# Hybrid sequence block with SSD, LRU and retention branches, then gated FFN

A Trainium2 kernel in Tile, and a series of changes to it. Each change is traced through the code, then its result is given.

The kernel records its operations in a `Plan` as buffers, readers, writers and priorities. It then list-schedules them over five queues and emits them under `tc.manual_schedule()`, taking each buffer's tile just before the operation that first writes it. Large projections run as a `Quad`: seven Strassen-type products on split F32R operands, accumulated in the PSUM banks "x", "y" and "z" and combined into four half outputs handed to `use(s, half, ...)`. `s` picks one of two strips of 128 channels and `half` one of two blocks of 512 tokens. Short causal convolutions carry the last three columns of half 0 to half 1 through the SBUF tile `halo`. `sum_sq` forms RMS sums on TensorE in four PSUM columns, one for each 128 tokens.

## The inputs

The reference program's inputs, by name, type and shape:

~~~text
x: float32 [1, 1024, 1024]
norm_mix: float32 [1, 1024]
w_in: float32 [1, 1024, 10768]
ssd_conv_w: float32 [1, 4, 1536]
ssd_conv_b: float32 [1, 1536]
ssd_dt_bias: float32 [1, 16]
ssd_a_log: float32 [1, 16]
ssd_d: float32 [1, 16]
ssd_norm: float32 [1, 1024]
lru_conv_w: float32 [1, 4, 1024]
lru_conv_b: float32 [1, 1024]
lru_w_a: float32 [1, 4, 256, 256]
lru_b_a: float32 [1, 1024]
lru_w_i: float32 [1, 4, 256, 256]
lru_b_i: float32 [1, 1024]
lru_lambda: float32 [1, 1024]
w_branch: float32 [1, 3, 1024, 1024]
w_o: float32 [1, 1024, 1024]
norm_ffn: float32 [1, 1024]
ffn_w_in: float32 [1, 1024, 6144]
ffn_conv_w: float32 [1, 3, 3072]
ffn_conv_b: float32 [1, 3072]
ffn_w_out: float32 [1, 3072, 1024]
norm_final: float32 [1024]
~~~

## The kernel

This version passes the check below. Parts that the changes do not touch are left out, as marked.

~~~python
import heapq
import numpy as np
import concourse.bass as bass
import concourse.tile as tile
from concourse import mybir
F32 = mybir.dt.float32
F32R = mybir.dt.float32r
AF = mybir.ActivationFunctionType
ALU = mybir.AluOpType
PSUM = bass.MemoryType.PSUM
DRAM = bass.MemoryType.DRAM
P = 128
T = 1024
D = 1024
KT = D // P
H = 512
NF = 24
EPS = 1e-6
W = H + 4
O = 4
SLOTS = {
    "E": 8,
# ... lines 23 to 30 left out
PSUMS = ("pd", "pc", "ch", "ps")
TABLES = {AF.Exp: "exp", AF.Sigmoid: "sig", AF.Tanh: "sig", AF.Silu: "silu",
          AF.Gelu_apprx_tanh: "gelu", AF.Sqrt: "sqrt", AF.Ln: "ln"}
class Buf:
    def __init__(self, name, tag, shape, dt):
        self.name, self.tag, self.shape, self.dt = name, tag, list(shape), dt
        self.t = None
        self.ops = 0
        self.writer = None
        self.readers = []
        self.slot = None
# ... lines 42 to 44 left out
class Plan:
    def __init__(self):
        self.ops = []
        self.queues = {}
    def buf(self, name, tag, shape=(P, W), dt=F32):
        return Buf(name, tag, shape, dt)
# ... lines 51 to 77 left out
    SWAP = 5.0
    LAG = {"PE": 0.2, "ACT": 0.16, "DVE": 0.14, "POOL": 0.1, "DMA": 0.0}
    def lag(self, a, engs):
        if a == "PE" and "PE" in engs:
            return 0.0
        return self.LAG[a] + (0.12 if "PE" in engs else 0.0)
    def schedule(self, slots):
# ... lines 85 to 101 left out
        def offer(o):
            for e in o.engs:
                heapq.heappush(ready[e], (o.prio, o.idx))
# ... lines 105 to 109 left out
        while events:
# ... lines 111 to 129 left out
            for e in engines:
# ... lines 131 to 133 left out
                while ready[e]:
# ... lines 135 to 138 left out
                    need = {}
                    ok = not (port > t and (e == "POOL" or (e == "DVE" and o.lock)))
                    for b in o.alloc:
                        k = need.get(b.tag, 0)
                        q = self.queues[b.tag]
                        if len(free[b.tag]) <= k or q[head[b.tag] + k] is not b:
                            ok = False
                            break
                        need[b.tag] = k + 1
# ... lines 148 to 161 left out
                    if item[0] > pick[0][0] + 4.0:
                        break
                if e == "DVE" and pick and pick[1].lock and "POOL" in pick[1].engs and busy["POOL"] <= t:
                    keep = []
                    while ready[e] and ready[e][0][0] < pick[0][0] + self.SWAP:
                        item = heapq.heappop(ready[e])
                        o = ops[item[1]]
                        if o.eng is not None:
                            continue
                        keep.append(item)
                        if not o.lock and not o.alloc:
                            keep.pop()
                            keep.append(pick[0])
# ... lines 175 to 187 left out
                dur = o.engs[e]
                if e == "ACT" and o.table is not None and o.table != table:
                    dur += 1.3
                    table = o.table
                o.eng, o.start, o.end = e, t, t + dur
                if e == "POOL" or (e == "DVE" and o.lock):
                    port = t + dur
                busy[e] = t + dur
                if e == "DMA":
                    o.end = t + dur + 2.15
                heapq.heappush(done, (o.end, o.idx, o))
                heapq.heappush(events, o.end)
                heapq.heappush(events, busy[e])
        assert n_done == len(ops), [
            (o.idx, o.engs, [b.name for b in o.bufs]) for o in ops if o.eng is None][:5]
        return sorted(ops, key=lambda o: (o.start, o.idx))
def fap(ap, n):
    return ap
class K:
    def __init__(self, tc, ins, out):
        self.tc, self.nc, self.i, self.out = tc, tc.nc, ins, out
        self.pl = Plan()
        self.now = 0.0
        self.nconv = 0
    def act(self, out, in_, func=AF.Copy, r=(), w=(), n=H, prio=None, scale=None, bias=None):
        kw = {}
        dur = 0.093 + 0.000833 * n
        def fn(e):
            kw = {}
            if scale is not None:
                kw["scale"] = scale() if callable(scale) else scale
            if bias is not None:
                kw["bias"] = bias() if callable(bias) else bias
            e.activation(out(), in_(), func, **kw)
        dur += 0.093 * ((scale is not None and callable(scale)) + (bias is not None))
        return self.pl.op({"ACT": dur}, fn, r, w, self.now if prio is None else prio, TABLES.get(func))
    def vec(self, fn, r, w, n=H, prio=None, pool=False, fast=False, dur=None):
        d = dur if dur else 0.07 + (0.00055 if fast else 0.00105) * n
        engs = {"DVE": d}
        if pool and not any(b.tag in PSUMS for b in list(r) + list(w)):
            engs["POOL"] = 0.15 + 0.0021 * n
        return self.pl.op(engs, fn, r, w, self.now if prio is None else prio)
    def gps(self, fn, r, w, n=H, prio=None):
        return self.pl.op({"POOL": 0.15 + 0.0021 * n}, fn, r, w, self.now if prio is None else prio)
    def pe(self, fn, dur, r, w, prio=None):
        return self.pl.op({"PE": dur}, fn, r, w, self.now if prio is None else prio)
    def dma(self, out, in_, r, w, kb=256, prio=None):
        self.pl.op({"DMA": max(0.46, kb / 360.0)}, lambda e: e.dma_start(out(), in_()), r, w,
                   self.now if prio is None else prio)
    def E(self, name, tag="E"):
        return self.pl.buf(name, tag)
    def R(self, name, tag, n=H):
        return self.pl.buf(name, tag, (P, n), F32R)
    def PS(self, name, tag="pc"):
        return self.pl.buf(name, tag, (P, H))
    def dram(self, name):
        b = self.pl.buf(name, None)
        b.t = self.dpool.tile([P, H], F32, name=name)
        return b
    def store(self, d, src, prio=None):
        self.dma(lambda: d.t, lambda: src.t[:, O:], [src], [d], prio=prio)
    def load(self, name, tag, d, prio=None):
        b = self.E(name, tag)
        self.dma(lambda: b.t[:, O:], lambda: d.t, [d], [b], prio=prio)
        return b
    def load_in(self, name, tag, ap, prio=None):
        b = self.E(name, tag)
        n = 1
        for s in ap.shape[1:]:
            n *= s
        assert n <= H
        self.dma(lambda: b.t[:, O : O + n], lambda: ap, [], [b], kb=n / 2, prio=prio)
        return b
    OPS = ("B11", "T2", "T1", "T3", "B21", "T4", "B22")
    def build_set(self, raws, order, name, prio):
        res = {}
        def split(key, p, b, pr):
            h = self.R(f"{name}{key}h{p}", f"{key}h{p}")
            l = self.R(f"{name}{key}l{p}", f"{key}l{p}")
            self.act(lambda: h.t, lambda: b.t[:, O:], r=[b], w=[h], prio=pr)
            self.vec(lambda e: e.tensor_tensor(l.t, b.t[:, O:], h.t.bitcast(F32), ALU.subtract),
                     [b, h], [l], pool=True, prio=pr)
            res[key, p] = (h, l)
        def sub(out, a, b, pr):
            self.vec(lambda e: e.tensor_tensor(out.t[:, O:], a.t[:, O:], b.t[:, O:], ALU.subtract),
                     [a, b], [out], pool=True, prio=pr)
        for n, p in enumerate(order):
            if callable(raws):
                (b11, b12), (b21, b22) = raws(p)
# ... lines 277 to 292 left out
    QT = 84 * 0.2135
    PROD = {1: ("A11", "B11", "x"), 6: ("S2", "T2", "y"), 2: ("A12", "B21", "x"), 7: ("S3", "T3", "y"),
            5: ("S1", "T1", "z"), 4: ("A22", "T4", "y"), 3: ("S4", "B22", "z")}
    ALL = (1, 5, 6, 2, 7, 4, 3)
    class Quad:
        def __init__(q, k, src, bset, order, name, use, tag="E"):
            q.k, q.src, q.bset, q.order, q.name, q.use, q.tag = k, src, bset, order, name, use, tag
            q.raw, q.sums, q.A, q.ps, q.e, q.done = {}, {}, {}, {}, {}, set()
        def load(q, t, strips):
            for s in strips:
                b = q.k.pl.buf(f"wr{s}_{q.name}{len(q.done)}", "WR", (P, KT * P))
                q.k.dma(lambda b=b: b.t, lambda s=s: q.src[:, s * KT * P : (s + 1) * KT * P], [], [b], kb=512,
                        prio=t - 22.0 + 0.1 * s)
                q.raw[s] = b
            q.sums, q.A = {}, {}
        def block(q, key):
            b, h = q.raw[int(key[1]) - 1], int(key[2]) - 1
            return b, (lambda: b.t[:, h * H : (h + 1) * H])
        SUMS = {"S1": ("A21", "A22", ALU.add), "S2": ("S1", "A11", ALU.subtract),
                "S3": ("A11", "A21", ALU.subtract), "S4": ("A12", "S2", ALU.subtract)}
        def operand(q, key, t):
            if key[0] == "A":
                return q.block(key)
            if key not in q.sums:
                x, y, op = q.SUMS[key]
                (a, aap), (b, bap) = q.operand(x, t), q.operand(y, t)
                if key == "S3":
                    s = q.k.PS(f"{q.name}{key}_{len(q.done)}", "ps")
                elif key == "S1":
                    s = q.k.PS(f"{q.name}{key}_{len(q.done)}", "ch")
                else:
                    s = a if key == "S2" else b
# ... lines 325 to 327 left out
        def prep(q, prods, t, step):
            for n, j in enumerate(prods):
                key = q.k.PROD[j][0]
                pr = t + n * step - 14.0
                b, ap = q.operand(key, pr)
                h = q.k.R(f"{q.name}{key}h", "AH")
                l = q.k.R(f"{q.name}{key}l", "AL")
                q.k.act(lambda h=h: h.t, ap, r=[b], w=[h], prio=pr)
                q.k.vec(lambda e, l=l, ap=ap, h=h: e.tensor_tensor(l.t, ap(), h.t.bitcast(F32), ALU.subtract),
                        [b, h], [l], pool=True, prio=pr)
                q.A[j] = (h, l)
        def comb(q, out, a, bank, pr):
            ps = q.ps[bank]
            q.k.vec(lambda e: e.tensor_tensor(out.t[:, O:], a.t[:, O:], ps.t, ALU.add), [a, ps], [out], prio=pr)
        def run(q, prods, t, step):
            k = q.k
            for n, j in enumerate(prods):
# ... lines 345 to 347 left out
                if start:
                    q.ps[bank] = k.PS(f"{bank}_{q.name}", "pd")
                ps = q.ps[bank]
                ah, al = q.A[j]
                for m, p in enumerate(q.order):
                    bh, bl = q.bset[bop, p]
                    def fn(e, m=m, p=p, bh=bh, bl=bl, ah=ah, al=al, ps=ps, start=start):
                        c = slice(p * P, (p + 1) * P)
                        kw = dict(skip_group_check=True)
                        e.matmul(ps.t, ah.t[:, c], bh.t, start=(start and m == 0), stop=False, **kw)
                        e.matmul(ps.t, ah.t[:, c], bl.t, start=False, stop=False, **kw)
                        e.matmul(ps.t, al.t[:, c], bh.t, start=False, stop=(m == 3), **kw)
                    k.pe(fn, 3 * 0.2145, [ah, al, bh, bl], [ps], prio=pr + 0.01 * m)
                q.done.add(j)
                k.now = end
                sb = lambda j: (lambda b=q.e[j]: b.t[:, O:])
                if j in (1, 6, 7):
                    o = q.e[{1: 1, 6: 2, 7: 3}[j]] = k.E(f"e{j}_{q.name}", q.tag)
                if j == 1:
                    k.act(lambda o=o: o.t[:, O:], lambda ps=ps: ps.t, r=[ps], w=[o], prio=end)
                elif j == 2:
                    q.use(0, 0, ps, lambda ps=ps: ps.t, True)
                elif j in (6, 7):
                    q.comb(o, q.e[1], "y", end)
                elif j == 4:
                    q.comb(q.e[1], q.e[1], "y", end)
                    q.use(1, 0, q.e[1], sb(1), False)
                elif j == 3:
                    q.comb(q.e[2], q.e[2], "z", end)
                    q.use(0, 1, q.e[2], sb(2), False)
                if j in (5, 7) and {5, 7} <= q.done:
                    q.comb(q.e[3], q.e[3], "z", end)
                if j in (4, 5, 7) and {4, 5, 7} <= q.done:
                    q.use(1, 1, q.e[3], sb(3), False)
    def quads(self, specs, bset, order, paces, early=2, defer=False):
        qs = [self.Quad(self, w, bset, order, name, use, tag) for w, name, use, tag in specs]
        first, late = (1, 2), (5, 3) if defer else ()
        mid = [j for j in self.ALL if j not in first and j not in late]
        prog = [(q, first, (0,)) for q in qs[:early]]
        prog += [(q, mid, (0, 1)) for q in qs[:early]]
        prog += [(q, [j for j in self.ALL if j not in late], (0, 1)) for q in qs[early:]]
        prog += [(q, late, (0, 1)) for q in qs if late]
        t = self.now
        for q, prods, strips in prog:
            step = paces[qs.index(q)] / 7
            q.load(t, strips)
            q.prep(prods, t, step)
            q.run(prods, t, step)
            t += step * len(prods)
        self.now = t
    def out_buf(self, name, buf, ap, ps, func=AF.Copy, tag="E"):
        o = self.E(f"o_{name}", tag) if ps else buf
        if ps or func != AF.Copy:
            self.act(lambda: o.t[:, O:], ap, func, r=[buf], w=[o])
        return o
    def use_func(self, dst, func=AF.Copy):
        def use(s, half, buf, ap, ps):
            d = dst(s, half)
            self.store(d, self.out_buf(d.name, buf, ap, ps, func))
        return use
    def conv(self, raw, halo, w, b, taps, name):
        cv = self.E(f"cv_{name}")
        if halo is None:
            self.vec(lambda e: e.memset(raw.t[:, O - 3 : O], 0.0), [], [raw], n=3)
        else:
            self.vec(lambda e: e.tensor_copy(raw.t[:, O - 3 : O], halo()), [self.halo], [raw], n=3)
        self.act(lambda: cv.t[:, O:], lambda: raw.t[:, O:], AF.Identity, r=[raw], w=[cv],
                 scale=lambda: w(taps - 1), bias=b)
        for s in range(1, taps):
            self.vec(lambda e, s=s: e.scalar_tensor_tensor(
                cv.t[:, O:], raw.t[:, O - s : W - s], w(taps - 1 - s), cv.t[:, O:], ALU.mult, ALU.add),
                [raw, cv], [cv])
        return cv
    def use_conv(self, dst, chan, w, b, taps, func, after=None):
        nq = self.nconv = self.nconv + 1
        def use(s, half, buf, ap, ps):
            ch = chan(s)
            d = dst(s, half)
            raw = self.out_buf(d.name, buf, ap, ps)
            h0 = nq % 4 * 8 + s * 4
            hs = slice(h0, h0 + 3)
            cv = self.conv(raw, (lambda: self.halo.t[:, hs]) if half else None,
                           lambda k: w(ch, k), lambda: b(ch), taps, d.name)
            if not half:
                self.vec(lambda e: e.tensor_copy(self.halo.t[:, hs], raw.t[:, W - 3 :]), [raw], [self.halo], n=3)
            if func is not None:
                self.act(lambda: cv.t[:, O:], lambda: cv.t[:, O:], func, r=[cv], w=[cv])
            self.store(d, cv)
        return use
    def rstd(self, acc, n, name):
        ps = self.PS(f"ss_{name}")
        self.pe(lambda e: e.matmul(ps.t, self.c["ones"], acc.t[:, O:], start=True, stop=True), 0.86,
                [acc], [ps])
        self.act(lambda: acc.t[:, O:], lambda: ps.t, AF.Ln, r=[ps], w=[acc], scale=1.0 / n,
                 bias=lambda: self.c["eps"])
        self.act(lambda: acc.t[:, O:], lambda: acc.t[:, O:], AF.Exp, r=[acc], w=[acc], scale=-0.5)
    def sum_sq(self, ps, sqs, first, last):
        def fn(e):
            for n, sq in enumerate(sqs):
                for s in range(4):
                    e.matmul(ps.t[:, s : s + 1], sq.t[:, O + s * P : O + (s + 1) * P], self.c["ones"][:, :1],
                             start=first and n == 0 and s == 0, stop=last and n == len(sqs) - 1, skip_group_check=True)
        self.pe(fn, 0.86 * len(sqs), sqs, [ps])
    def rstd_ps(self, ps, n, tmp):
        r = lambda: tmp.t[:, O : O + 4]
        self.act(r, lambda: ps.t[:, :4], AF.Sqrt, r=[ps], w=[tmp], n=4, scale=1.0 / n,
                 bias=lambda: self.c["eps"])
        self.vec(lambda e: e.reciprocal(r(), r()), [tmp], [tmp], dur=0.1)
        self.pe(lambda e: [e.matmul(ps.t[:, s * P : (s + 1) * P], tmp.t[:, O + s, None].to_broadcast([P, P]),
                                    self.c["ident"], start=True, stop=True) for s in range(4)], 0.87, [tmp], [ps])
        return ps
    def add_sq(self, acc, b, name, tag="L", tmp=None):
        if acc.writer is None:
            self.act(lambda: acc.t[:, O:], lambda: b.t[:, O:], AF.Square, r=[b], w=[acc])
        else:
            sq = tmp or self.E(f"sq_{name}", tag)
            self.act(lambda: sq.t[:, O:], lambda: b.t[:, O:], AF.Square, r=[b], w=[sq])
            self.vec(lambda e: e.tensor_tensor(acc.t[:, O:], acc.t[:, O:], sq.t[:, O:], ALU.add),
                     [acc, sq], [acc], pool=True)
    def scale_by(self, b, g, r):
        rap = lambda: r.t if r.tag == "pc" else r.t[:, O:]
        self.vec(lambda e: e.scalar_tensor_tensor(b.t[:, O:], b.t[:, O:], g(), rap(), ALU.mult, ALU.mult),
                 [b, r], [b])
# ... lines 471 to 486 left out
    CONSTS = [("ident", P), ("tri", P), ("norm_mix", 8), ("norm_ffn", 8), ("norm_final", 8),
              ("ssd_norm", 8), ("lru_b_a", 8), ("lru_b_i", 8), ("lru_conv_b", 8), ("lru_lambda", 8),
              ("ssd_d", 8), ("ssd_conv_b", 12), ("ssd_conv_w", 48), ("lru_conv_w", 32),
              ("ffn_conv_w", 72), ("ffn_conv_b", 24), ("dt_bias", 16), ("a_log", 16), ("k_dec", 4), ("sel", 16)]
    def load_consts(self):
        nc, sm = self.nc, self.small
        n = sum(s for _, s in self.CONSTS)
        t = sm.tile([P, n], F32, name="consts")
        nc.sync.dma_start(t, self.i["consts"])
        self.c, o = {}, 0
        for name, s in self.CONSTS:
            self.c[name] = t[:, o : o + s]
            o += s
        ones = sm.tile([P, P], F32, name="ones")
        nc.vector.memset(ones, 1.0)
        eps = sm.tile([P, 1], F32, name="eps")
        nc.vector.memset(eps, EPS)
        self.c["ones"], self.c["eps"] = ones, eps
        self.dt, self.acs, self.sd, self.dec = (
            sm.tile([P, KT, 16], F32, name=n) for n in ("dt", "acs", "sd", "dec"))
        self.sel = sm.tile([P, 16], F32R, name="selr")
        nc.vector.tensor_copy(self.sel, self.c["sel"])
        self.cc = sm.tile([P, KT], F32, name="lru_c")
        self.lcar = sm.tile([P, KT], F32, name="lru_carry")
        self.halo = self.fixed("halo", sm.tile([P, 32], F32, name="halo"))
        self.Bdt = self.fixed("dt_", None)
        self.Bcc = self.fixed("cc_", None)
        self.Bcar = self.fixed("car_", None)
    def fixed(self, name, t):
        b = self.pl.buf(name, None)
        b.t = t
        b.writer = self.pl.op({"DVE": 0.0}, lambda e: None, [], [], -1e9).idx
        return b
    def start(self):
        pl, c = self.pl, self.c
        x = [[None, None] for _ in range(KT)]
        for t in range(2):
            ps = self.PS(f"ss_mix{t}")
            for k in range(KT):
                self.now = -60.0 + 8 * t + 0.7 * k
                x[k][t] = self.load_in(f"x{k}_{t}", "C" if k % 4 < 2 else "E",
                                       self.i["xT"][k][:, t * H : (t + 1) * H])
                sq = self.E(f"sqx{k}_{t}", "L")
                self.act(lambda sq=sq: sq.t[:, O:], lambda b=x[k][t]: b.t[:, O:], AF.Square, r=[x[k][t]], w=[sq])
                self.sum_sq(ps, [sq], k == 0, k == KT - 1)
            self.rstd_ps(ps, D, sq)
            for k in range(KT):
                self.scale_by(x[k][t], lambda k=k: c["norm_mix"][:, k : k + 1], ps)
        self.now = -40.0
        wdt = pl.buf("wdt", "L", (P, KT * 16))
        self.dma(lambda: wdt.t, lambda: self.i["w_dt"], [], [wdt], kb=64)
        dtc = []
        for t in range(2):
# ... lines 540 to 546 left out
            dtc.append(d)
        bset = self.build_set(x, range(4), "h", -20.0)
        self.now = 20.0
        pt = self.PS("ps_dtT")
        def tr(e):
            for ch in range(8):
                s = slice(O + (ch % 4) * P, O + (ch % 4) * P + P)
                e.transpose(pt.t[:, ch * 16 : ch * 16 + 16], dtc[ch // 4].t[:16, s], c["ident"][:16, :16])
        self.pe(tr, 0.6, dtc, [pt])
        tmp = self.E("sp_tmp", "L")
        strict = self.load_in("strict", "L", self.i["strict"])
        pc = self.PS("ps_cs")
        f2 = "p c h -> p (c h)"
        v = self.nc.vector
        a_ = lambda: tmp.t[:, O : O + P]
        def soft(e):
            g = [tmp.t[:, O + j * 64 : O + (j + 1) * 64] for j in range(7)]
            for j in range(2):
                cs = slice(j * 4, j * 4 + 4)
                dr = g[5]
                v.tensor_tensor(dr.rearrange("p (c h) -> p c h", h=16),
# ... lines 568 to 574 left out
        def sums(e):
            for j, m in enumerate((c["tri"], strict.t[:, O : O + P], c["ones"])):
                e.matmul(pc.t[:, j * P : (j + 1) * P], m, a_(), start=True, stop=True)
        pl.op({"DVE": 9.0}, soft, [pt], [tmp], self.now)
        self.pe(sums, 0.7, [tmp, strict], [pc])
        self.act(lambda: self.acs.rearrange(f2), lambda: pc.t[:, :P], r=[pc], w=[self.Bdt], n=P)
        self.act(lambda: self.sd.rearrange(f2), lambda: pc.t[:, P : 2 * P], AF.Exp, r=[pc], w=[self.Bdt], n=P)
        self.act(lambda: self.dec.rearrange(f2), lambda: pc.t[:, 2 * P : 3 * P], AF.Exp, r=[pc], w=[self.Bdt],
                 n=P)
        hs, tm = self.R("acs_hi", "L", P), self.R("acs_tm", "L")
        self.act(lambda: hs.t, lambda: self.acs.rearrange(f2), r=[self.Bdt], w=[hs], n=P)
        self.vec(lambda e: e.memset(tm.t.bitcast(F32), 0.0), [], [tm])
# ... lines 587 to 598 left out
        def lam(e):
            v = self.nc.vector
            g = [tmp2.t[:, O + j * 8 : O + j * 8 + 8] for j in range(6)]
            v.tensor_scalar(g[5], c["lru_lambda"], -1.0, None, ALU.mult)
            self.softplus(self.cc, g[5], g[:5])
            v.tensor_scalar(self.cc, self.cc, -8.0, None, ALU.mult)
        tmp2 = self.E("sp_tmp2", "L")
        self.pl.op({"DVE": 4.0}, lam, [], [tmp2, self.Bcc], self.now + 10)
        return bset
    def ssd(self, pd, zd, yd, p0, unit):
        c = self.c
        acc = [self.E(f"acc_ssd{t}", "K") for t in range(2)]
# ... lines 611 to 638 left out
        return acc
    def ssd_pair(self, j, t, g, cm, btm, cbt, car, pd, zd, yd, acc, now):
        c = self.c
        nm = f"{j}_{t}"
# ... lines 643 to 703 left out
        def diag(e):
            for s in range(4):
                for hh in range(2):
                    q = O + s * P + hh * 64
                    e.matmul(psy.t[hh * 64 : hh * 64 + 64, s * P : (s + 1) * P], xdt.t[:, q : q + 64],
                             at(m[hh], s), start=True, stop=True)
# ... lines 710 to 759 left out
            def fn(e, g=g, p_=p_):
                for k in range(2):
                    s = slice((2 * g + k) * P, (2 * g + k + 1) * P)
                    h, l = xr[k]
                    e.matmul(p_.t, wh.t[:, s], h.t, start=(k == 0), stop=False)
                    e.matmul(p_.t, wh.t[:, s], l.t, start=False, stop=False)
                    e.matmul(p_.t, wl.t[:, s], h.t, start=False, stop=(k == 1))
# ... lines 767 to 796 left out
    def ret(self, qd, kd, vd, sgd, yd, gl, p0, unit):
        n = 0
        for h in range(4):
            tbl = self.load_in(f"tbl{h}", "C", self.i["ret_tbl"][h])
            car = self.E(f"rcar{h}", "C")
            for t in range(2):
                self.now = p0 + n * unit
                n += 1
                self.ret_half(h, t, tbl, car, qd, kd, vd, sgd, yd, gl[h])
# ... lines 806 to 861 left out
            def fn(e, py=py, x=vt[e_], s_=st[e_], sc=sc, qx=qx, t=t):
                for s in range(4):
                    d = slice(s * P, (s + 1) * P)
                    first = t == 0 and s == 0
                    e.matmul(py.t[:, d], at(x, s), at(sc, s), start=True, stop=first)
                    if not first:
                        e.matmul(py.t[:, d], at(s_, s), at(qx, s), start=False, stop=True)
# ... lines 869 to 882 left out
    def record(self, gl):
# ... lines 884 to 894 left out
        def named(kind, base):
            def dst(s, half):
                return pd.setdefault((kind, base + s, half), self.dram(f"{kind}{base + s}_{half}"))
            return dst
# ... lines 899 to 903 left out
        def q(name, use, pace):
            specs.append((src(), name, use, "E"))
            paces.append(pace)
            tnow[0] += pace
# ... lines 908 to 939 left out
        for nb, b in enumerate((0, 2, 1)):
            self.now = now = tend + nb * (4 * self.QT + 6)
            def raws(p, b=b, now=now):
                res = []
                for k in (p, p + 4):
                    res.append([self.load(f"yl{b}_{k}{t}", "C", yd[b][k][t], prio=now - 20 + p) for t in range(2)])
                    if b == 0:
                        self.now = now - 15 + p
                        for t in range(2):
                            self.scale_by(res[-1][t], lambda k=k: c["ssd_norm"][:, k : k + 1], rs[t])
                return res
            bset = self.build_set(raws, R4, f"y{b}", now - 12)
            self.now = now
            nd = {}
            specs = []
            res = [[None, None] for _ in range(KT)]
            for j in R4:
                def use(s, half, buf, ap, ps, j=j, nb=nb, b=b, md=md, nd=nd, res=res):
                    k = j + 4 * s
                    g = self.load(f"gl{b}_{k}{half}", "L" if nb < 2 or j < 2 else "L", pd["gt", b, k, half],
                                  prio=self.now - 8)
                    out = g if not ps and nb < 2 else buf
                    if ps:
                        out = self.E(f"m{b}_{k}{half}", self.rtag(j) if nb == 2 else "E")
                    else:
                        out = buf
                    self.vec(lambda e: e.tensor_tensor(out.t[:, o], ap(), g.t[:, o], ALU.mult),
                             [buf, g], [out], pool=not ps)
                    if nb:
                        m = self.load(f"ml{b}_{k}{half}", "L", md[k, half], prio=self.now - 8)
                        self.vec(lambda e: e.tensor_tensor(out.t[:, o], out.t[:, o], m.t[:, o], ALU.add),
                                 [out, m], [out], pool=True)
                    if nb < 2:
                        nd[k, half] = dr(f"md{nb}_{k}{half}")
                        self.store(nd[k, half], out)
                    else:
                        res[k][half] = out
                specs.append((i["w_branch"][b, j], f"br{b}{j}", use, self.rtag(j) if nb == 2 else "E"))
            self.quads(specs, bset, R4, [self.QT] * 4)
            md = nd
        now = self.now + 6
        bset = self.build_set(res, R4, "mg", now - 12)
        self.now = now
        acc = [self.E(f"acc_ffn{t}", "K") for t in range(2)]
        x2 = [[None, None] for _ in range(KT)]
        xd = {}
        specs = []
        for j in R4:
            def use(s, half, buf, ap, ps, j=j):
                k = j + 4 * s
                x = self.load_in(f"xx{k}{half}", "L", i["xT"][k][:, half * H : (half + 1) * H], prio=self.now - 8)
                out = self.E(f"x2_{k}{half}", self.rtag(j)) if ps else buf
                self.vec(lambda e: e.tensor_tensor(out.t[:, o], ap(), x.t[:, o], ALU.add), [buf, x], [out],
                         pool=not ps)
                xd[k, half] = dr(f"xd{k}{half}")
                self.store(xd[k, half], out)
                self.add_sq(acc[half], out, f"f{k}{half}", tmp=x)
                x2[k][half] = out
            specs.append((i["w_o"][j], f"wo{j}", use, self.rtag(j)))
        self.quads(specs, bset, R4, [self.QT] * 4, defer=True)
        for t in range(2):
            ps = self.PS(f"ss_ffn{t}")
            self.sum_sq(ps, [acc[t]], True, True)
            self.rstd_ps(ps, D, acc[t])
            for k in range(KT):
                self.scale_by(x2[k][t], lambda k=k: c["norm_ffn"][:, k : k + 1], ps)
        now = self.now + 10
        bset = self.build_set(x2, R4, "h2", now - 10)
        self.now = now
        fw = lambda ch, k: c["ffn_conv_w"][:, ch * 3 + k : ch * 3 + k + 1]
        fb = lambda ch: c["ffn_conv_b"][:, ch : ch + 1]
        gd = {}
        specs = []
        for f in range(NF):
            cvs = {}
            def use(s, half, buf, ap, ps, f=f, cvs=cvs):
                if s == 0:
                    raw = self.out_buf(f"fa{f}{half}", buf, ap, ps)
                    hs = slice(f % 4 * 8, f % 4 * 8 + 3)
                    cv = self.conv(raw, (lambda: self.halo.t[:, hs]) if half else None,
                                   lambda k: fw(f, k), lambda: fb(f), 3, f"fa{f}{half}")
                    if not half:
                        self.vec(lambda e: e.tensor_copy(self.halo.t[:, hs], raw.t[:, W - 3 :]), [raw],
                                 [self.halo], n=3)
                    self.act(lambda: cv.t[:, o], lambda: cv.t[:, o], AF.Gelu_apprx_tanh, r=[cv], w=[cv])
                    cvs[half] = (cv, cv)
                else:
                    cvs[half, 1] = buf
                if half in cvs and (half, 1) in cvs:
                    a, u = cvs[half][0], cvs[half, 1]
                    self.vec(lambda e: e.tensor_tensor(a.t[:, o], a.t[:, o], u.t[:, o], ALU.mult), [a, u], [a],
                             pool=True)
                    gd[f, half] = dr(f"g{f}{half}")
                    self.store(gd[f, half], a)
            specs.append((i["ffn_in"][f], f"ff{f}", use, "E"))
        self.quads(specs, bset, R4, [self.QT] * NF)
        acc = [self.E(f"acc_fin{t}", "K") for t in range(2)]
        x3 = [[None, None] for _ in range(KT)]
        for ch in range(3):
            now = self.now + (4 if ch else 0)
            def raws(p, ch=ch, now=now):
                return [[self.load(f"gl{ch}_{k}{t}", "C", gd[8 * ch + k, t], prio=now - 30 + p) for t in range(2)]
                        for k in (p, p + 4)]
            bset = self.build_set(raws, R4, f"g{ch}", now - 12)
            self.now = now
            nd = {}
            specs = []
            for j in R4:
                def use(s, half, buf, ap, ps, j=j, ch=ch, xd=xd, nd=nd):
                    k = j + 4 * s
                    x = self.load(f"xl{ch}_{k}{half}", "L", xd[k, half], prio=self.now - 8)
                    out = self.E(f"x3_{ch}{k}{half}", self.rtag(j) if ch == 2 else "E") if ps else buf
                    self.vec(lambda e: e.tensor_tensor(out.t[:, o], ap(), x.t[:, o], ALU.add), [buf, x], [out],
                             pool=not ps)
                    if ch < 2:
                        nd[k, half] = dr(f"xe{ch}{k}{half}")
                        self.store(nd[k, half], out)
                    else:
                        self.add_sq(acc[half], out, f"e{k}{half}", tmp=x)
                        x3[k][half] = out
                specs.append((i["ffn_out"][ch, j], f"fo{ch}{j}", use, self.rtag(j) if ch == 2 else "E"))
            self.quads(specs, bset, R4, [self.QT] * 4, defer=ch == 2)
            xd = nd
        for t in range(2):
# ... lines 1064 to 1066 left out
            for k in range(KT):
                b = x3[k][t]
                self.scale_by(b, lambda k=k: c["norm_final"][:, k : k + 1], ps)
                d = self.pl.buf(f"out{k}{t}", None)
                d.t = self.out[k][:, t * H : (t + 1) * H]
                self.store(d, b)
    @staticmethod
    def rtag(j):
        return "C" if j < 2 else "E"
    PACE = (18.0, 25.0)
    UNIT = (14.0, 18.0, 22.0)
    def use_rot(self, pd, h):
        tabs = {}
        o = slice(O, W)
        def use(s, half, buf, ap, ps):
            if half not in tabs:
                hc = slice(half * H, (half + 1) * H)
                tabs[half] = [self.load_in(f"{n}{h}{half}", "E", self.i[n][:, hc], prio=self.now - 10)
                              for n in ("cos", "sin")]
            cos, sin = tabs[half]
            b = self.out_buf(f"rot{h}{s}{half}", buf, ap, ps)
            t = self.E(f"rt{h}{s}{half}")
            for a, z in ((0, 64), (64, 0)):
                self.vec(lambda e, a=a, z=z: e.tensor_tensor(
                    t.t[a : a + 64, o], b.t[z : z + 64, o], sin.t[z : z + 64, o], ALU.mult), [b, sin], [t])
            self.vec(lambda e: e.tensor_tensor(b.t[:, o], b.t[:, o], cos.t[:, o], ALU.mult), [b, cos], [b],
                     pool=True)
            self.vec(lambda e: e.tensor_tensor(b.t[:, o], b.t[:, o], t.t[:, o], ALU.add), [b, t], [b], pool=True)
            d = pd["qk"[s], h, half] = self.dram(f"rot{'qk'[s]}{h}{half}")
            self.store(d, b)
        return use
    def run(self, gl):
        tc, nc = self.tc, self.nc
        with tc.tile_pool(name="small", bufs=1) as small, \
                tc.tile_pool(name="big", bufs=1) as pool, \
                tc.tile_pool(name="psum", bufs=1, space=PSUM) as psum, \
                tc.tile_pool(name="dram", bufs=1, space=DRAM) as dpool:
            self.small, self.dpool = small, dpool
            self.load_consts()
            self.record(gl)
            slots = dict(SLOTS)
            for key in self.OPS:
                for p in range(4):
                    for s in "hl":
                        slots[f"{key}{s}{p}"] = 1
            ops = self.pl.schedule(slots)
            eng = {"PE": nc.tensor, "ACT": nc.scalar, "DVE": nc.vector, "POOL": nc.gpsimd, "DMA": nc.sync}
            with tc.manual_schedule():
                for op in ops:
                    for b in op.alloc:
                        pl = psum if b.tag in PSUMS else pool
                        b.t = pl.tile(b.shape, b.dt, name=b.name, tag=f"{b.tag}_{b.slot}")
                    op.fn(eng[op.eng])
def pairs():
    z0, xbc, dt, ly, lx, q, k, vv, rg, gt = np.cumsum([0, 1024, 1536, 16, 1024, 1024, 512, 512, 1024, 1024])
    st = lambda base, n: np.arange(base + n * P, base + (n + 1) * P)
    eo = lambda a: np.concatenate([a[0::2], a[1::2]])
    two = lambda base: [(st(base, 2 * j), st(base, 2 * j + 1)) for j in range(4)]
    res = [(st(xbc, 8), st(xbc, 9)), (st(xbc, 10), st(xbc, 11))] + two(xbc) + two(z0) + two(lx)
    res += [(eo(st(q, h)), eo(st(k, h))) for h in range(4)]
    res += two(vv) + two(rg) + two(ly)
    for b in range(3):
        res += [(st(gt, 8 * b + j), st(gt, 8 * b + j + 4)) for j in range(4)]
    return res, dt
def layout(inp):
    f = {k: np.asarray(v) for k, v in inp.items()}
    o = {}
    def strips(w, cols):
        kt = w.shape[0] // P
        a = np.stack([np.stack([w[:, s].reshape(kt, P, P) for s in pr]) for pr in cols])
        return np.ascontiguousarray(a.transpose(0, 3, 1, 2, 4)).reshape(len(cols), P, 2 * kt * P)
    st = lambda n: np.arange(n * P, (n + 1) * P)
    four = [(st(j), st(j + 4)) for j in range(4)]
# ... lines 1140 to 1145 left out
    o["ffn_in"] = strips(f["ffn_w_in"][0], [(st(j), st(j + NF)) for j in range(NF)])
    o["ffn_out"] = np.stack([strips(f["ffn_w_out"][0, ch * D : (ch + 1) * D], four) for ch in range(3)])
    lr = np.stack([f["lru_w_a"][0], f["lru_w_i"][0]])
    lr = lr.reshape(2, 4, 2, P, 2, P).transpose(1, 4, 3, 0, 2, 5)
# ... lines 1150 to 1189 left out
def kernel(**inputs):
# ... lines 1191 to 1195 left out
    ins = {
        k[3:-5]: nc.dram_tensor(k, a.shape, mybir.dt.from_np(a.dtype), kind="ExternalInput").ap()
        for k, a in arrays.items()
    }
    out = nc.dram_tensor("out_0_dram", (KT, P, T), F32, kind="ExternalOutput").ap()
# ... lines 1201 to 1206 left out
~~~

## The check

Each version is built for the chip and then run in the instruction-level simulator with its race detector on. The run must end, and the outputs must be finite and agree with the reference within bounds. A version can fail by a data race (a PSUM bank conflict among them), a semaphore race, a deadlock, NaN or inf, wrong values, a read of memory that it has not written, or a refusal by the build. The simulator fills memory that was never written with NaN and refuses most reads of bytes that still belong to an earlier tile. Tile gives a tile its slot at its first write; tiles of one tag take their slots in the order in which the code first writes them, while other ready work may be reordered; a deadlock over slots is found when the kernel is built.

## Change 1, to the kernel above

~~~diff
--- before.py
+++ after.py
@@ -377,7 +377,6 @@
                     q.use(0, 1, q.e[2], sb(2), False)
                 if j in (5, 7) and {5, 7} <= q.done:
                     q.comb(q.e[3], q.e[3], "z", end)
-                if j in (4, 5, 7) and {4, 5, 7} <= q.done:
                     q.use(1, 1, q.e[3], sb(3), False)
     def quads(self, specs, bset, order, paces, early=2, defer=False):
         qs = [self.Quad(self, w, bset, order, name, use, tag) for w, name, use, tag in specs]
~~~

The change removes the test on products 4, 5 and 7, so `q.use(1, 1, q.e[3], sb(3), False)` now runs under the test on products 5 and 7 alone. Two things are to be checked: whether `q.e[3]` holds its final sum when that call is made, and whether the `halo` columns that `use_conv` reads for `s` 1, half 1 have by then been written by `use(1, 0, ...)`.

With `defer`, product 5 comes after 4 and the call keeps its place at j = 5. Without it, a quad follows `ALL`, (1, 5, 6, 2, 7, 4, 3), or, when split, runs 1, 2 and then 5, 6, 7, 4, 3. Either way products 1, 2, 5, 6 and 7 are done at j = 7. `q.e[3]` has just been formed from `q.e[1]` and bank "y", and the second `comb` adds bank "z", which holds product 5 alone because 3 comes later. The sum is final there.

`use(1, 0, ...)` stands under `elif j == 4`, one product later. So under `use_conv` the half 1 call comes first, and `conv` records `e.tensor_copy(raw.t[:, O - 3 : O], halo())`. With `h0 = nq % 4 * 8 + s * 4` and s = 1, its columns are 4 to 6, 12 to 14, 20 to 22 or 28 to 30.

`load_consts` takes `halo` without a memset, and `fixed` attaches an empty operation. The FFN fills only columns 0 to 2 of each group of eight. In the first convolved quad the first write of these columns is that of its own `use(1, 0, ...)`, which is recorded after the copy. The copy reads unwritten bytes.

Verdict: it reads memory that it has not written, or goes out of bounds.

Result: the version read memory that it had not written, or went out of bounds.

~~~text
RuntimeError: Attempt to read data for sbuf tensor halo_80 (id: 16) accessed memory that's uninitialized
~~~

## Change 2, to the kernel above

~~~diff
--- before.py
+++ after.py
@@ -379,7 +379,7 @@
                     q.comb(q.e[3], q.e[3], "z", end)
                 if j in (4, 5, 7) and {4, 5, 7} <= q.done:
                     q.use(1, 1, q.e[3], sb(3), False)
-    def quads(self, specs, bset, order, paces, early=2, defer=False):
+    def quads(self, specs, bset, order, paces, early=0, defer=False):
         qs = [self.Quad(self, w, bset, order, name, use, tag) for w, name, use, tag in specs]
         first, late = (1, 2), (5, 3) if defer else ()
         mid = [j for j in self.ALL if j not in first and j not in late]
@@ -446,7 +446,7 @@
             for n, sq in enumerate(sqs):
                 for s in range(4):
                     e.matmul(ps.t[:, s : s + 1], sq.t[:, O + s * P : O + (s + 1) * P], self.c["ones"][:, :1],
-                             start=first and n == 0 and s == 0, stop=last and n == len(sqs) - 1, skip_group_check=True)
+                             start=first and n == 0, stop=last and n == len(sqs) - 1, skip_group_check=True)
         self.pe(fn, 0.86 * len(sqs), sqs, [ps])
     def rstd_ps(self, ps, n, tmp):
         r = lambda: tmp.t[:, O : O + 4]
~~~

The change sets the default of `early` in `quads` to 0 and lets all four matmuls of the first square in `sum_sq` carry `start`. Two things are to be checked: whether each `Quad`, run without the split, finds its strips and banks in the order it needs, and whether all four columns of `ps` keep accumulating across successive `sum_sq` calls.

With `early` 0, `qs[:early]` is empty and `prog` holds one entry per quad with strips (0, 1), plus the `late` entries under `defer`. `load` fetches both strips before `prep`. Product 1 is first into bank "x", 5 into "z" and 6 into "y". Without `defer`, S2 overwrites S1 only after product 5's operand is split, and S4 overwrites S2 after product 6's; with it, `load` empties `q.sums` before products 5 and 3, so the sums are formed anew. This place holds.

In `sum_sq` the four matmuls write columns 0 to 3 of one bank, each on 128 partitions. The Trainium skill's PSUM page says that a matmul with the first flag clears the written bits of the whole 2 KiB bank, leaving the data. At k = 0 all four now carry `start`, so after s = 3 only column 3 keeps its bit.

At k = 1 `start` is false. Columns 0 to 2 find clear bits and are overwritten, losing the squares of `x[0]`; column 3 accumulates. `start` makes eight such calls for each `ps`, so those columns sum 896 of 1024 features. With features of equal size the reciprocal RMS grows by sqrt(8/7), about 7 percent, for 384 tokens of every 512, and `scale_by` multiplies it into the branch input.

Verdict: it gives wrong values.

Result: the version gave wrong values.

~~~text
output 0 (1, 1024, 1024): relative error 1.153e-01 (under 2e-2 is asked for); farthest at (0, 865, 544): 14.71203327178955 for 5.157944679260254
~~~

## Change 3, to the kernel above

~~~diff
--- before.py
+++ after.py
@@ -379,7 +379,7 @@
                     q.comb(q.e[3], q.e[3], "z", end)
                 if j in (4, 5, 7) and {4, 5, 7} <= q.done:
                     q.use(1, 1, q.e[3], sb(3), False)
-    def quads(self, specs, bset, order, paces, early=2, defer=False):
+    def quads(self, specs, bset, order, paces, early=0, defer=False):
         qs = [self.Quad(self, w, bset, order, name, use, tag) for w, name, use, tag in specs]
         first, late = (1, 2), (5, 3) if defer else ()
         mid = [j for j in self.ALL if j not in first and j not in late]
~~~

The change sets the default of `early` in `quads` from 2 to 0, so the first two quads are no longer split and interleaved. Two things are to be checked: whether the `WR` strips and in-place sums of each quad are first written in an order the slots allow, and whether each `use(s, 0, ...)` is still traced before the `use(s, 1, ...)` that needs its `halo` columns.

With `early` 0, `qs[:early]` is empty, so without `defer` each quad has one entry with strips (0, 1) and the order 1, 5, 6, 2, 7, 4, 3; with it, products 5 and 3 stay in a `late` entry. The first two quads each load one `WR` strip fewer than before. Both strips are read only by that quad's `prep`, so the next quad's loads wait on operations recorded earlier. The sequence fits the slots, because every spec from the third on takes it in the kernel above; where `rtag` gives the first two quads the tag "C" instead, the four tiles of each are kept as outputs in either order. Without `defer`, `prep` splits S1 for product 5 before S2 replaces it for 6, and S4 replaces S2 at product 3, after S2 was split; with it, `load` empties `q.sums` before products 5 and 3, so the sums are formed anew.

`use(0, 0, ...)` comes at j = 2 and `use(0, 1, ...)` at j = 3, the last product. At j = 4 `use(1, 0, ...)` is called, and the following test then calls `use(1, 1, ...)`. The printed calls that pass `defer`, `w_o` and the last `ffn_out`, have a `use` without `halo`. An undeferred quad finishes before the next begins, so no other quad's `use` falls between its halves. Each bank still adds the same products in the same order: 1, 2; 6, 7, 4; 5, 3.

Verdict: it passes the check.

Result: the version passed the check.
